# A change to a kernel

A Trainium2 kernel in raw Bass. Each change is traced through the code before it is run; then its result is given, and at the end why.

## The inputs

From the reference program:

~~~python
D_MODEL = 1024
BATCH = 1
SEQ = 256
DEPTH = 1
CHUNK = 64
LEFT_CHUNKS = 8
BAND = LEFT_CHUNKS + 1
N_HEADS = 16
HEAD_DIM = 64
D_ATTN = N_HEADS * HEAD_DIM
MAX_REL = 128
D_RNN = D_MODEL
N_RG_BLOCKS = 16
RG_BLOCK = D_RNN // N_RG_BLOCKS
CONV_W = 4
RG_C = 8.0
D_FF = ((8 * D_MODEL // 3 + 255) // 256) * 256
IN_COLS = 3 * D_ATTN + 2 * D_RNN + 2 * D_MODEL
EPS = 1e-6
NEG_INF = -1e30
DEPTH_2 = 2
N_MIXERS = 2
DN_HEADS = 8
DN_HEAD_DIM = 128
DN_DIM = DN_HEADS * DN_HEAD_DIM
DN_CONV = 4
DN_CHUNK = 64
DN_IN = 4 * DN_DIM + 2 * DN_HEADS
MB_HEADS = 8
MB_HEAD_DIM = D_MODEL // MB_HEADS
MB_DIM = MB_HEADS * MB_HEAD_DIM
MB_BLOCK = 256
MB_TOPK = 3
MB_QCHUNK = 16
D_FF_2 = 4 * D_MODEL
RMS_EPS = 1e-6
N_DN_LAYERS = (DEPTH_2 + 1) // 2
N_MB_LAYERS = DEPTH_2 // 2
_drawn_inputs = setup_inputs
def setup_inputs(seed=0):
    out = dict(first_inputs(seed))
    for name, value in second_inputs(seed + 1).items():
        if name != "x":
            out[name + "_2"] = value
    return out
def setup_inputs(seed=0):
    import zlib
    import numpy as np
    out = dict(_drawn_inputs(seed))
    spreads = {}
    factors = {'b_merge': 32.961,
     'conv_b': 2.708,
     'b_rg_r': 59.542,
     'b_rg_i': 39.567,
     'mix_norm_g_2': 2.701,
     'dn_out_norm_g_2': 5.394,
     'final_norm_g_2': 7.711,
     'mlp_norm_g_2': 8.0}
    for name, (base, spread) in spreads.items():
        noise = np.random.default_rng([zlib.crc32(name.encode()), seed]).standard_normal(out[name].shape)
        drawn = base * np.exp(spread * noise) if base else spread * noise
        out[name] = __import__('jax').numpy.asarray(drawn.astype(out[name].dtype))
    for name, factor in factors.items():
        out[name] = (out[name] * factor).astype(out[name].dtype)
    return out
~~~

## The kernel

This version passes the check below. Parts that the changes do not touch are left out, as marked.

~~~python
from contextlib import ExitStack
import concourse.bass as bass
from concourse import mybir
F32 = mybir.dt.float32
F32R = mybir.dt.float32r
ALU = mybir.AluOpType
ACT = mybir.ActivationFunctionType
AX_X = mybir.AxisListType.X
P = 128
D = 1024
TOK = 256
KB = D // P
TT = TOK // P
# ... lines 14 to 16 left out
KROWS = CW // D
# ... lines 18 to 20 left out
EPS = 1e-6
# ... lines 22 to 37 left out
        self.name, self.first, self.n = name, first, n
# ... lines 39 to 46 left out
        self.seg, self.j, self.i = seg, j, i
        self.base = seg.first + j
# ... lines 49 to 62 left out
def steps(eng, seg, body, head=0, tail=0):
    for j in range(head):
        body(Step(seg, j, None))
    turns = (seg.n - head - tail) // SLOTS
    at = head
    if turns >= 2:
        with eng.Fori(0, turns, 1) as i:
            for j in range(SLOTS):
                body(Step(seg, head + j, i))
        at += turns * SLOTS
    for j in range(at, seg.n):
        body(Step(seg, j, None))
class Chain:
# ... lines 76 to 81 left out
    def wait(self, eng, n=None):
        eng.wait_ge(self.sem, self.n if n is None else n)
def build(nc, a):
    seg = plan()
    K1 = 1024
    base = -(-nc.sbuf_base // 64) * 64
    def sb(name, shape, dt, kib):
        return nc.alloc_sbuf_tensor_at(name, shape, dt, offset=base + int(kib * K1) // 32 * 32)
    RC = sb("RC", [P, 4], F32, 111.3)
# ... lines 91 to 93 left out
    Z = 111.75
# ... lines 95 to 102 left out
    IDENT = sb("IDENT", [P, P], F32, 105)
    ONES = sb("ONES", [P, P], F32, 105.5)
    NALI = sb("NALI", [P, TOK], F32, 106)
# ... lines 106 to 109 left out
    EPSC = sb("EPSC", [P, 1], F32, 109.5)
# ... lines 111 to 119 left out
    GC = sb("GC", [P, 16], F32, 110.8)
    EGC = sb("EGC", [P, 16], F32, 110.9)
    BETA = sb("BETA", [P, 16], F32, 111)
    BEG = sb("BEG", [P, 8], F32, 111.1)
    LAST = sb("LAST", [P, 8], F32, 111.2)
# ... lines 125 to 142 left out
    HH = sb("HH", [P, 32, TOK], F32R, Z + 0)
    HL = sb("HL", [P, 32, TOK], F32R, Z + 32)
    SG = sb("SG", [P, SLOTS, 512], F32, Z + 64)
    HP = sb("HP", [P, SLOTS, 512], F32, Z + 70)
    UQ = sb("UQ", [P, 24, TOK + 3], F32, Z + 0)
# ... lines 148 to 157 stand in the diff
    LM = sb("LM", [P, 7, P], F32, Z + 91.5)
    SQK = sb("SQK", [P, KB, TOK], F32, Z + 64.5)
    TAP2 = sb("TAP2", [P, 2, TOK], F32, Z + 80.5)
    TX = sb("TX", [P, 8, P], F32, Z + 0)
    TY = sb("TY", [P, 16, P], F32, Z + 8)
# ... lines 163 to 165 left out
    VB = sb("VB", [P, 16, P], F32, 96)
    KD = sb("KD", [P, 8, P], F32, Z + 40.5)
# ... lines 168 to 171 left out
    OD = sb("OD", [P, KB, TOK], F32, Z + 16)
    DOH = sb("DOH", [P, KB, TOK], F32R, Z + 32.5)
    DOL = sb("DOL", [P, KB, TOK], F32R, Z + 8)
    OSQ = sb("OSQ", [P, KB, TOK], F32, Z + 56.5)
# ... lines 176 to 182 left out
    with ExitStack() as ctx:
        PS = ctx.enter_context(nc.psum_tensor("PS", [P, 8, 512], F32))
        def sem(name):
            return ctx.enter_context(nc.semaphore(name))
        raw_in = [sem(f"raw_in{s}") for s in range(SLOTS)]
        x_in = [sem(f"x_in{p}") for p in range(4)]
        piece_in = [sem(f"piece_in{p}") for p in range(6)]
        hi_done = sem("hi_done")
# ... lines 191 to 205 stand in the diff
        block = ctx.enter_context(nc.Block())
        def cols(w, c0, n=NCOL):
            return w.rearrange("(k p) n -> p k n", p=P)[:, :, bass.ds(c0, n)]
        def rows(w, r0):
            return w.rearrange("(k p) n -> p k n", p=P)[:, bass.ds(r0, KROWS), :]
        def source(name, rel):
            if name in ("xr", "qk", "v", "gr", "gab"):
                first = {"xr": 3072, "qk": 0, "v": 2048, "gr": 4096, "gab": 5120}[name]
# ... lines 214 to 273 left out
        def split_hi(act, st, ahead="next"):
# ... lines 275 to 281 left out
            act.activation(WH[:, k], RAW[:, k], ACT.Copy).then_inc(hi_done, 1)
        def split_lo(dve, st, ahead="next"):
# ... lines 284 to 288 left out
            dve.tensor_tensor(WL[:, k], RAW[:, k], WH[:, k].bitcast(F32), ALU.subtract).then_inc(lo_done, 1)
        def product(pe, out, wh, wl, xh, xl, start, stop):
            pe.matmul(out, wh, xh, start=start, stop=False, skip_group_check=True)
            pe.matmul(out, wh, xl, start=False, stop=False, skip_group_check=True)
            return pe.matmul(out, wl, xh, start=False, stop=stop, skip_group_check=True)
        def bank_free(pe, st):
            if st.i is not None or st.base >= SLOTS:
                pe.wait_ge(freed[st.slot], st.uses(-SLOTS))
        def order_of(pieces):
# ... lines 298 to 309 stand in the diff
                    pe.wait_ge(pieces[0], pieces[1] + k // 2 + 1)
                out = PS[:, st.slot, b * TOK:(b + 1) * TOK]
                part = slice(b * P, b * P + P)
                first = k == 0 and (pieces is None or b == 0)
                if tokens_out:
                    mm = product_t(pe, out, xh[:, k, part], xl[:, k, part], h[:, k], l[:, k], first, k == KB - 1)
                else:
                    mm = product(pe, out, h[:, k, part], l[:, k, part], xh[:, k], xl[:, k], first, k == KB - 1)
            mm.then_inc(mm_done, 1)
# ... lines 319 to 324 left out
        def multiply_wide(pe, st, pieces=None, between=None):
# ... lines 326 to 329 left out
            for n, (b, k) in enumerate(order_of(pieces)):
                if n == KB and between:
                    between()
                if pieces is not None and b == 0 and k % 2 == 0:
                    pe.wait_ge(pieces[0], pieces[1] + k // 2 + 1)
# ... lines 335 to 345 left out
        def multiply_rows(pe, st, ready):
# ... lines 347 to 350 left out
            first = st.i is None and st.j == 0
# ... lines 352 to 355 left out
            for k, b in order:
                xh = HH[:, bass.ds(st.rel * KROWS + k, 1), :].rearrange("p k t -> p (k t)")
                xl = HL[:, bass.ds(st.rel * KROWS + k, 1), :].rearrange("p k t -> p (k t)")
# ... lines 359 to 523 left out
        def attn_shift(dve, ch, n):
            moba = n >= 8
            dve.wait_ge(s_.scored, n + 1)
            for e, (h, *_) in enumerate(heads(n)):
                for t, w in ((0, P), (1, TOK)):
                    cols_ = slice(P * t, P * t + w)
                    if moba:
                        bias, out = NALI[:, TOK - w:TOK], dict(in0=NALI[:, TOK - w:TOK], in1=PS[:, 3 + e, cols_])
# ... lines 532 to 536 left out
            for e in range(2):
                for t, w in ((0, P), (1, TOK)):
                    ch.wait(dve, ch.n - 3)
                    ch(dve.tensor_reduce(out=NMX[:, 2 * e + t:2 * e + t + 1], in_=PR[:, e, P * t:P * t + w],
                                         axis=AX_X, op=ALU.max))
# ... lines 542 to 573 left out
        def attn_pv(pe, n):
# ... lines 575 to 579 left out
            for e, (_, _, _, vc, out) in enumerate(heads(n)):
                pt = turned_to(n)
                first, past, own = (queries(pt[:, e, P * b:P * b + P], n) for b in range(3))
# ... lines 583 to 590 left out
        def attn_oh(act, n):
            act.wait_ge(s_.pv_done, n + 1)
            b, ps = out_blocks(n)
            act.activation(OH[:, b], ps, ACT.Copy).then_inc(s_.oh_done, 1)
        def attn_ol(dve, n):
            dve.wait_ge(s_.oh_done, n + 1)
            b, ps = out_blocks(n)
            dve.tensor_tensor(OL[:, b], ps, OH[:, b].bitcast(F32), ALU.subtract).then_inc(s_.ol_done, 1)
        LEVELS = 6
        STEPS = 4 * LEVELS
        def halves(ap, n):
            w = 1 << (1 + n // 4)
            both = ap.rearrange("p s (b two w) -> p s b two w", two=2, w=w)
            return both[:, :, :, 0], both[:, :, :, 1]
        def packed(ap, n, systems_):
            w = 1 << (1 + n // 4)
# ... lines 607 to 615 stand in the diff
            return ap.rearrange("p (c t) -> p c t", c=2)
        def bank(st):
            return two(PS[:, st.slot, :])
        @block.sync
        def _(sp):
# ... lines 621 to 626 left out
            sp.wait_ge(s_.ext_ready, 1)
            sp.dma_start(ext_dram, EXT[:]).then_inc(s_.ext_out, 16)
            sp.wait_ge(s_.wri_zero, 1)
            sp.wait_ge(s_.pool, 2)
            for r, w in enumerate(("w_rg_r", "w_rg_i")):
                for e in range(2):
                    sp.dma_start(WRI[64 * e:64 * e + 64, r, :, 64 * e:64 * e + 64],
                                 a[w].rearrange("(j e) d f -> e d j f", e=2)[e]).then_inc(s_.wri_in, 16)
# ... lines 635 to 642 left out
        def _(pool):
# ... lines 644 to 650 left out
            pool.affine_select(out=IDENT[:], in_=IDENT[:], compare_op=ALU.not_equal, fill=1.0, base=0,
                               pattern=[[-1, P]], channel_multiplier=1).then_inc(s_.const, 1)
# ... lines 653 to 660 left out
            pool.affine_select(out=NALI[:], in_=NALI[:], compare_op=ALU.is_ge, fill=NEG, base=P,
                               pattern=[[-1, TOK]], channel_multiplier=1).then_inc(s_.const, 1)
# ... lines 663 to 691 left out
            pc.wait(pool)
# ... lines 693 to 697 left out
            for p in range(4):
                pool.wait_ge(s_.scanned, 2 * p + 2)
                blk = slice(2 * p, 2 * p + 2)
                pool.tensor_tensor(XN[:, blk], XN[:, blk], GR[:, blk], ALU.mult).then_inc(s_.hs_ready, 1)
# ... lines 702 to 705 left out
            pc(pool.memset(LM[:], 1.0))
            pc.wait(pool)
            pc(pool.affine_select(out=TRI[:], in_=TRI[:], compare_op=ALU.is_ge, fill=0.0, base=0,
                                  pattern=[[1, P]], channel_multiplier=-1))
            pc(pool.affine_select(out=NEGL[:], in_=NEGL[:], compare_op=ALU.is_gt, fill=NEG, base=0,
# ... lines 711 to 720 stand in the diff
                m = LM[:, l].rearrange("p (b c) -> p b c", c=w)
                pc(pool.affine_select(out=m, in_=m, compare_op=ALU.is_ge, fill=0.0, base=0,
                                      pattern=[[-w, P // w], [0, w]], channel_multiplier=1))
                pc.wait(pool)
                pc(pool.affine_select(out=m, in_=m, compare_op=ALU.is_ge, fill=0.0, base=w - 1,
                                      pattern=[[w, P // w], [0, w]], channel_multiplier=-1))
            norm_add(pool, pc, 1)
            add_rows(pool, seg["fo"])
            pool.wait_ge(mm_done, seg["fo"].first + seg["fo"].n)
            pc.wait(pool)
            pool.memset(UQ[:, :, 0:3], 0.0).then_inc(s_.uq_zero, 1)
            def last_tap(st):
# ... lines 733 to 740 left out
                pool.tensor_tensor(y, y, TAP2[:], ALU.add).then_inc(s_.tapped, 1)
            steps(pool, seg["dq"], lambda st: last_tap(st) if st.i is not None or st.j else None, head=3, tail=3)
            last_tap(Step(seg["dq"], seg["dq"].n, None))
            pool.wait_ge(s_.gc_done, 1)
            for g in range(4):
                r = slice(4 * g, 4 * g + 4)
                by = GC[:, r, None].to_broadcast([P, 4, P])
# ... lines 748 to 763 stand in the diff
                    ins = pool.tensor_copy(packed(AMF[(n // 4) % 2][:, 2 * g + e], n, 2), halves(pair(AM, n, e), n)[0])
                ins.then_inc(s_.amf_out, 1)
            pool.wait_ge(s_.amf_out, STEPS)
            pool.wait_ge(s_.rh_ready, 1)
            pool.wait_ge(s_.xl_ready, 12)
            pool.wait_ge(s_.ba_done, 1)
            pc(pool.tensor_tensor(H[:], H[:], RH[:, None, :].to_broadcast([P, KB, TOK]), ALU.mult))
            pc.wait(pool)
            pool.tensor_tensor(H[:], H[:], VEC[:, fg:fg + KB, None].to_broadcast([P, KB, TOK]), ALU.mult).then_inc(s_.h2, 1)
            pool.wait_ge(s_.zs_done, 4)
            pool.tensor_scalar(ZS[:], ZS[:], vec("dn_out_norm_g_2", 0), 1.0, ALU.mult, ALU.mult).then_inc(s_.zg_done, 1)
# ... lines 775 to 779 left out
        def hidden_hi(act, st, width, back=1):
            k = slot_of(st, -back)
            act.activation(hid(HH, st, width, back), HP[:, k, 0:width * TOK].rearrange("p (c t) -> p c t", c=width),
                           ACT.Copy).then_inc(s_.hh_done, 1)
        def hid(t, st, width, back):
            return t[:, bass.ds(st.rel_at(-back) * width, width), :]
        def hidden_lo(dve, st, width, earlier, back=1):
# ... lines 787 to 802 left out
        def _(act):
# ... lines 804 to 926 left out
            def tap0(st):
                for b in range(2):
                    blk = st.rel_at(-1) * 2 + b
                    act.activation(QKV[:, bass.ds(blk, 1), :], UQ[:, bass.ds(blk, 1), 0:TOK], ACT.Copy,
                                   scale=vec("dn_conv_w_2", blk)).then_inc(s_.tap0, 1)
            def silu(st):
                blk = QKV[:, bass.ds(st.rel_at(-3) * 2, 2), :]
                act.activation(blk, blk, ACT.Silu).then_inc(s_.silu_done, 1)
            def dq(st):
# ... lines 936 to 938 left out
                if st.i is None and st.j == 1:
                    act.wait_ge(s_.ba_done, 1)
                    for c in range(TT):
                        act.activation(BETA[:, 8 * c:8 * c + 8], PS[:, 3, 256 + 16 * c:264 + 16 * c], ACT.Sigmoid,
                                       scale=RC[:, c:c + 1]).then_inc(s_.beta_done, 1)
# ... lines 944 to 946 left out
                if st.i is None and st.j == 2:
                    act.wait_ge(s_.gc_done, 1)
                    act.activation(EGC[:], GC[:], ACT.Exp).then_inc(s_.sm_ready, 1)
# ... lines 950 to 957 left out
            for st in (Step(seg["dz"], j, None) for j in range(4)):
# ... lines 959 to 963 left out
                if st.j == 0:
                    act.activation(SQK[:], QKV[:, 8:16], ACT.Square).then_inc(s_.l2sq, 1)
                if st.j == 1:
                    act.activation(XN[:], QKV[:, 0:8], ACT.Square).then_inc(s_.l2sq, 1)
                if st.j <= 2:
                    act.wait_ge(s_.tapped, q.local(-3))
                    silu(q)
                if st.j >= 2:
                    for g in (2 * st.j - 4, 2 * st.j - 3):
# ... lines 973 to 990 stand in the diff
                    ins = act.activation(packed(YF[:, 2 * (n % 4) + e], n, 2), halves(pair(TY, n, e), n)[0], ACT.Copy)
                ins.then_inc(s_.yf_out, 1)
            pack_y(0)
            for n in range(STEPS):
# ... lines 995 to 997 left out
                act.wait_ge(s_.x_done, n + 1)
                if n >= 4:
                    act.wait_ge(s_.q_done, n - 3)
                act.activation(TX[:, 2 * g:2 * g + 2], two(PS[:, 2 + n % 2, 0:TOK]), ACT.Copy).then_inc(s_.x_out, 1)
# ... lines 1002 to 1015 stand in the diff
                def up(st):
                    split_hi(act, st)
                    if st.i is None and st.j == 1:
                        norm_root(act, 3 + 2 * layer)
# ... lines 1020 to 1046 left out
        def _(dve):
# ... lines 1048 to 1165 left out
            for st in (Step(seg["ro"], j, None) for j in range(4)):
                blk = slice(2 * st.j, 2 * st.j + 2)
# ... lines 1168 to 1189 left out
            def gated(st):
# ... lines 1191 to 1209 left out
            def taps(st):
                for t in range(2):
                    for b in range(2):
                        blk = st.rel_at(-1) * 2 + b
# ... lines 1214 to 1223 left out
            def dq(st):
# ... lines 1225 to 1227 left out
                if st.i is None and st.j == 1:
# ... lines 1229 to 1236 left out
                    ch.wait(dve)
                    dve.tensor_scalar(GT[:], GT[:], -1.0, None, ALU.mult).then_inc(s_.g_ready, 1)
                if st.i is None and st.j == 2:
                    dve.wait_ge(s_.gc_sum, 1)
                    dve.tensor_copy(GC[:], PS[:, 3, 320:336]).then_inc(s_.gc_done, 1)
                    dve.wait_ge(s_.sm_ready, 4)
# ... lines 1243 to 1250 left out
            def four(b):
                return PS[:, b, :].rearrange("p (n i) -> p n i", n=4)
            def exponents(g):
                r = slice(4 * g, 4 * g + 4)
# ... lines 1255 to 1302 stand in the diff
                if n >= 4:
                    dve.wait_ge(s_.q_done, n - 3)
                dve.tensor_tensor(P1[:, 2 * g:2 * g + 2], two(PS[:, n % 2, 0:TOK]),
                                  LM[:, 1 + n // 4, None, :].to_broadcast([P, 2, P]), ALU.mult).then_inc(s_.p1_out, 1)
            def take_off(n):
                g = n % 4
                upper = halves(TY[:, 4 * g:4 * g + 4], n)[1]
                dve.wait_ge(s_.q_done, n + 1)
                dve.tensor_tensor(upper, upper, packed(PS[:, 4 + n % 2, 0:TOK], n, 4), ALU.subtract).then_inc(s_.ty_out, 1)
            def read_turned(n):
# ... lines 1313 to 1330 stand in the diff
                dve.tensor_copy(VN[:, 4 * g:4 * g + 4], four(6 + g)).then_inc(s_.vn0_out, 1)
            for g in range(2):
                dve.wait_ge(s_.s_done, g + 1)
                dve.tensor_copy(ST[:, 4 * g:4 * g + 4], four(2 + g)).then_inc(s_.s_out, 1)
# ... lines 1335 to 1359 stand in the diff
                def square(st):
                    split_lo(dve, st)
                    if st.i is None and st.j == 2:
                        norm_scale(dve, ch, 3 + 2 * layer)
# ... lines 1364 to 1404 left out
        def _(pe):
            def times_x(m, tokens_out=False):
                def body(st):
                    if st.i is not None:
                        return multiply(pe, st, XH, XL, None, tokens_out)
                    multiply(pe, st, XH, XL, None if st.j else (s_.xl_ready, 4 * m), tokens_out,
                             between=lambda: norm_point(pe, m, 2 * st.j))
                    norm_point(pe, m, 2 * st.j + 1)
                return body
            def times_x_wide(m):
                def body(st):
                    if st.i is not None:
                        return multiply_wide(pe, st)
                    multiply_wide(pe, st, None if st.j else (s_.xl_ready, 4 * m),
                                  between=lambda: norm_point(pe, m, 2 * st.j))
# ... lines 1420 to 1456 left out
            steps(pe, seg["ao"], lambda st: multiply(pe, st, OH, OL))
            steps(pe, seg["ro"], lambda st: multiply(pe, st, XH, XL, (s_.y_done, 0) if st.j == 0 else None))
            steps(pe, seg["wo"], lambda st: multiply(pe, st, OH, OL, (s_.ml_done, 0) if st.j == 0 else None))
            steps(pe, seg["fi"], times_x_wide(1), head=3)
            rows_banks_free(pe, seg["fi"])
# ... lines 1462 to 1467 stand in the diff
                return mm
            def decay_rows(g):
                if g >= 2:
                    pe.wait_ge(s_.b_read, g - 1)
                pe.wait_ge(s_.gc_done, 1)
                rows_of(GC, 4 * g, 6 + g % 2).then_inc(s_.b_done, 1)
            def dq(st):
# ... lines 1475 to 1480 left out
                if st.i is None and st.j == 1:
                    for c in range(TT):
                        for k in range(KB):
                            mm = pe.matmul(PS[:, 3, 256 + 16 * c:384 + 16 * c].rearrange("p (r e) -> p r e", e=16),
                                           H[:, k, c * P:(c + 1) * P], WBA[:, k, None, :].to_broadcast([P, KB, 16]),
                                           start=(k == 0), stop=(k == KB - 1))
                    mm.then_inc(s_.ba_done, 1)
                if st.i is None and st.j == 2:
                    pe.wait_ge(s_.g_ready, 1)
                    pe.matmul(PS[:, 3, 320:336], TRI[:], GT[:], start=True, stop=True).then_inc(s_.gc_sum, 1)
            steps(pe, seg["dq"], dq, head=3, tail=3)
            for st in (Step(seg["dz"], j, None) for j in range(4)):
# ... lines 1493 to 1542 stand in the diff
            def level_p1(n):
                pe.wait_ge(s_.ty_out, n + 1)
# ... lines 1545 to 1552 stand in the diff
                mm.then_inc(s_.p1_done, 1)
            def level_q(n):
                pe.wait_ge(s_.p1_out, n + 1)
                pe.wait_ge(s_.x_out, n + 1)
# ... lines 1557 to 1564 stand in the diff
                mm.then_inc(s_.q_done, 1)
            def turn(u):
# ... lines 1567 to 1576 stand in the diff
                mm.then_inc(s_.tr_done, 1)
            for n in range(STEPS + 2):
                if n < STEPS:
                    level_p1(n)
# ... lines 1581 to 1591 stand in the diff
                mm.then_inc(s_.vn0, 1)
            for g in range(2):
                pe.wait_ge(s_.ty_out, 4 + 20 + g + 3)
                for e in range(4):
                    n = 4 * g + e
                    mm = pe.matmul(four(g)[:, e], KBT[:, n], TY[:, 8 + n], start=True, stop=True)
                mm.then_inc(s_.w_done, 1)
            for g in range(2):
                pe.wait_ge(s_.vn0_out, g + 1)
                pe.wait_ge(s_.x_out, STEPS)
                for e in range(4):
                    n = 4 * g + e
                    mm = pe.matmul(four(2 + g)[:, e], KD[:, n], VN[:, n], start=True, stop=True)
                mm.then_inc(s_.s_done, 1)
            for g in range(2):
                pe.wait_ge(s_.s_out, g + 1)
                pe.wait_ge(s_.w_out, g + 1)
                for e in range(4):
                    n = 4 * g + e
# ... lines 1611 to 1617 stand in the diff
                    out = PS[:, OB[u], e * TOK:(e + 1) * TOK]
                    pe.matmul(out[:, 0:P], VN[:, h], AT[:, h], start=True, stop=True, skip_group_check=True)
# ... lines 1620 to 1639 stand in the diff
                rows_banks_free(pe, seg[f"u{layer}"])
                steps(pe, w, lambda st: multiply_rows(pe, st, st.local(HBASE[f"u{layer}"])), head=1, tail=1)
            mlp(0)
            pe.wait_ge(s_.const, 3)
            for t in range(12):
                st = moba_step(t)
                multiply(pe, st, XH, XL, None if t else (s_.xl_ready, 16), tokens_out=t >= 8,
                         between=lambda: norm_point(pe, 4, 2 * t))
# ... lines 1648 to 1695 left out
~~~

## The check

Each version is built for the chip and then run in the instruction-level simulator with its race detector on. The run must end, and the outputs must be finite and agree with the reference within bounds. A version can fail by a data race, a semaphore race, a deadlock, NaN or inf, wrong values, a read of memory that it has not written, or a refusal by the build. The simulator fills memory that was never written with NaN and refuses most reads of bytes that still belong to an earlier tile.

## Change 1, to the kernel above

~~~diff
--- before.py
+++ after.py
@@ -148,10 +148,15 @@
     QKV = sb("QKV", [P, 24, TOK], F32, Z + 24.5)
     ZS = sb("ZS", [P, KB, TOK], F32, Z + 48.5)
     AM = sb("AM", [P, 16, P], F32, Z + 56.5)
-    CM = sb("CM", [P, 16, P], F32, Z + 64.5)
     AT = sb("AT", [P, 16, P], F32, Z + 72.5)
-    RNC = sb("RNC", [P, 32], F32, Z + 82.5)
-    RNS = sb("RNS", [P, 32], F32, Z + 82.75)
+    RNC = sb("RNC", [P, 16], F32, Z + 82.5)
+    RNS = sb("RNS", [P, 16], F32, Z + 82.6)
+    RK2 = sb("RK2", [P, 16], F32, Z + 82.7)
+    RK = sb("RK", [P, 16], F32, Z + 82.8)
+    BRK2 = sb("BRK2", [P, 16], F32, Z + 82.9)
+    BRK = sb("BRK", [P, 16], F32, Z + 83)
+    RNQ = sb("RNQ", [P, 16], F32, Z + 83.1)
+    ODD = sb("ODD", [P, 1], F32, 111.7)
     TRI = sb("TRI", [P, P], F32, Z + 90)
     NEGL = sb("NEGL", [P, P], F32, Z + 90.5)
     NEGU = sb("NEGU", [P, P], F32, Z + 91)
@@ -191,15 +196,15 @@
         lo_done = sem("lo_done")
         mm_done = sem("mm_done")
         freed = [sem(f"freed{s}") for s in range(SLOTS)]
-        names = """rows_scaled vec_in wri_in kq_done tr_done on2 tab_in ext_ready ext_out bias_in row_in out_done const wri_zero
+        names = """rows_scaled vec_in wri_in tr_done on2 tab_in ext_ready ext_out bias_in row_in out_done const wri_zero
           bias_masked sq_done sq_added sum_done sd_done second_in rc_ready
           rows_ready rh_ready xh_ready xl_ready rows_done h4 h2 prep gab_done sg_in zs_done xout scored
           shifted exped scaled turned pt_ready pv_done oh_done ol_done conv_done rg_done gates_done th_done
           ea_done mu_ready rt_done ri_done scanned gl_done hs_ready yh_done y_done mix_ready mh_done ml_done
           dve pool sg_done hp_done hh_done hl_done tap0 tap1 tap2 tap3 tapped silu_done ba_done beta_done
-          ey_done g_ready gc_sum gc_done sm_ready l2sq l2sum l2sd rnc unit_rows l2done b_done b_read dt_ready
-          d_done ab_done gk_done a_done at_done ct_done vt_out c_done p1_done p1_out q_done x_done x_out
-          amf_out yf_out ty_out zg_done vn0 vn0_out s_done s_out w_done w_out vn1 vn1_out o_done o_out osq osum osd
+          ey_done g_ready gc_sum gc_done sm_ready l2sq l2sum l2sd rnc brk rnq ty_even b_done b_read dt_ready
+          d_done ab_done gk_done a_done ct_done vt_out p1_done p1_out q_done x_done x_out
+          amf_out yf_out ty_out zg_done vn0 vn0_out s_done s_out w_done w_out vn1 vn1_out o_done o_out osq osum ostat osd
           orows gated uq_zero yy oo low_out hi_piece lo_piece sp_ready""".split()
         s = {n: sem(n) for n in names}
         s_ = type("Sems", (), s)
@@ -298,12 +303,14 @@
             if pieces is None:
                 return [(b, k) for b in range(2) for k in range(KB)]
             return [(b, k) for p in range(0, KB, 2) for b in range(2) for k in (p, p + 1)]
-        def multiply(pe, st, xh, xl, pieces=None, tokens_out=False, between=None):
+        def multiply(pe, st, xh, xl, pieces=None, tokens_out=False, between=None, beside=None):
             pe.wait_ge(lo_done, st.count())
             bank_free(pe, st)
             h = WH[:, st.slot].rearrange("p (k n) -> p k n", k=KB)
             l = WL[:, st.slot].rearrange("p (k n) -> p k n", k=KB)
             for n, (b, k) in enumerate(order_of(pieces)):
+                if n == 4 and beside:
+                    beside()
                 if n == KB and between:
                     between()
                 if pieces is not None and b == 0 and k % 2 == 0:
@@ -607,9 +614,10 @@
             return ap.rearrange("p (s b w) -> p s b w", s=systems_, w=w)
         def pair(t, n, e):
             return t[:, 4 * (n % 4) + 2 * e:4 * (n % 4) + 2 * e + 2]
-        UB = (3, 4, 6, 7, 0, 1, 2, 5)
+        UB = (6, 7, 3, 4)
         OB = (6, 7, 0, 1)
-        RB = (2, 3, 5, 6)
+        RB = (2, 3, 4, 5)
+        TURNS = 14
         def moba_step(t):
             return Step(seg["mq"], t, None) if t < 8 else Step(seg["mv"], t - 8, None)
         def two(ap):
@@ -711,10 +719,13 @@
                                   pattern=[[-1, P]], channel_multiplier=1))
             pc(pool.affine_select(out=NEGU[:], in_=NEGU[:], compare_op=ALU.is_ge, fill=NEG, base=0,
                                   pattern=[[1, P]], channel_multiplier=-1))
-            m = LM[:, 0].rearrange("p (b two) -> p b two", two=2)
-            pc(pool.memset(m[:, :, 1], 0.0))
+            first = LM[:, 0, 0:P // 2]
+            pc(pool.memset(first, 0.0))
             pc.wait(pool)
-            pc(pool.affine_select(out=m[:, :, 0], in_=m[:, :, 0], compare_op=ALU.is_equal, fill=0.0, base=-1,
+            pc(pool.affine_select(out=first, in_=first, compare_op=ALU.not_equal, fill=1.0, base=-1,
+                                  pattern=[[-2, P // 2]], channel_multiplier=1))
+            pc.wait(pool)
+            pc(pool.affine_select(out=first, in_=first, compare_op=ALU.not_equal, fill=-1.0, base=0,
                                   pattern=[[-2, P // 2]], channel_multiplier=1))
             for l in range(1, 7):
                 w = 1 << l
@@ -748,16 +759,15 @@
                 pool.wait_ge(s_.b_read, g + 1)
                 pool.tensor_tensor(AM[:, r], AM[:, r], by, ALU.add).then_inc(s_.dt_ready, 1)
                 pool.tensor_tensor(AT[:, r], AT[:, r], by, ALU.subtract).then_inc(s_.dt_ready, 1)
+            pool.wait_ge(s_.brk, 1)
             for g in range(4):
                 am = AM[:, 4 * g:4 * g + 4]
                 pool.wait_ge(s_.d_done, 2 * g + 1)
-                pool.tensor_tensor(am, am, BETA[:, 4 * g:4 * g + 4, None].to_broadcast([P, 4, P]), ALU.mult).then_inc(s_.ab_done, 1)
-            for g in range(4):
-                pool.wait_ge(s_.a_done, g + 1)
-                pool.tensor_tensor(CM[:, 4 * g:4 * g + 4], AM[:, 4 * g:4 * g + 4],
-                                   LM[:, 0, None, :].to_broadcast([P, 4, P]), ALU.mult).then_inc(s_.c_done, 1)
+                pool.tensor_tensor(am, am, BRK2[:, 4 * g:4 * g + 4, None].to_broadcast([P, 4, P]), ALU.mult).then_inc(s_.ab_done, 1)
             for n in range(STEPS):
                 g = n % 4
+                if n < 4:
+                    pool.wait_ge(s_.a_done, g + 1)
                 if n >= 8:
                     pool.wait_ge(s_.p1_done, n - 7)
                 for e in range(2):
@@ -973,18 +983,18 @@
                         for t, d in enumerate((AM, AT)):
                             act.wait_ge(s_.dt_ready, 2 * g + t + 1)
                             act.activation(d[:, 4 * g:4 * g + 4], d[:, 4 * g:4 * g + 4], ACT.Exp).then_inc(s_.d_done, 1)
-            for u in range(2):
-                act.wait_ge(s_.l2sum, u + 1)
-                act.activation(RNS[:, 16 * u:16 * u + 16], PS[:, 4 + u, 0:16], ACT.Sqrt, bias=EPSC[:]).then_inc(s_.l2sd, 1)
+            odd_even = TY[:].rearrange("p n (i two) -> p n i two", two=2)
+            act.activation(odd_even[:, :, :, 0], IDENT[:].rearrange("p (i two) -> p i two", two=2)[:, None, :, 0]
+                           .to_broadcast([P, 16, P // 2]), ACT.Copy).then_inc(s_.ty_even, 1)
+            act.wait_ge(s_.brk, 1)
+            act.activation(RK[:], RK2[:], ACT.Sqrt).then_inc(s_.l2sd, 1)
             for j in range(4):
                 zs = ZS[:, 2 * j:2 * j + 2]
                 st = Step(seg["dz"], j, None)
                 act.wait_ge(freed[st.slot], st.uses())
                 act.activation(zs, zs, ACT.Silu).then_inc(s_.zs_done, 1)
             def pack_y(n):
-                if n < 4:
-                    act.wait_ge(s_.ct_done, 4)
-                else:
+                if n >= 4:
                     act.wait_ge(s_.x_done, n - 3)
                 act.wait_ge(s_.ty_out, n + 1)
                 for e in range(2):
@@ -1002,14 +1012,26 @@
             for g in range(2):
                 act.wait_ge(s_.w_done, g + 1)
                 act.activation(NW[:, 4 * g:4 * g + 4], PS[:, g, :].rearrange("p (n i) -> p n i", n=4), ACT.Copy, scale=-1.0).then_inc(s_.w_out, 1)
-            for u in range(4):
-                act.wait_ge(s_.o_out, u + 1)
-                act.activation(OSQ[:, 2 * u:2 * u + 2], OD[:, 2 * u:2 * u + 2], ACT.Square).then_inc(s_.osq, 1)
-            act.wait_ge(s_.osum, 1)
-            act.activation(RNS[:, 0:16], PS[:, 4, 0:16], ACT.Sqrt, bias=EPSC[:], scale=1.0 / P).then_inc(s_.osd, 1)
-            for u in range(4):
+            def head_squares(u):
+                act.wait_ge(s_.o_done, u + 1)
+                act.activation(OSQ[:, 2 * u:2 * u + 2], two(PS[:, OB[u], :]), ACT.Square).then_inc(s_.osq, 1)
+            def head_roots(v):
+                r = slice(8 * v, 8 * v + 8)
+                act.wait_ge(s_.ostat, v + 1)
+                act.activation(RNS[:, r], RNS[:, r], ACT.Sqrt).then_inc(s_.osd, 1)
+            def head_high(u):
                 act.wait_ge(s_.on2, u + 1)
                 act.activation(DOH[:, 2 * u:2 * u + 2], OD[:, 2 * u:2 * u + 2], ACT.Copy).then_inc(s_.oo, 1)
+            head_squares(0)
+            head_squares(1)
+            head_roots(0)
+            head_squares(2)
+            head_squares(3)
+            head_high(0)
+            head_high(1)
+            head_roots(1)
+            head_high(2)
+            head_high(3)
             residual("do", 3)
             def mlp(layer):
                 sq = squares_ready(HBASE[f"u{layer}"])
@@ -1255,48 +1277,60 @@
                 dve.wait_ge(s_.b_done, g + 1)
                 ch(dve.tensor_tensor(AM[:, r], NEGL[:, None, :].to_broadcast([P, 4, P]), four(6 + g % 2), ALU.subtract))
                 dve.tensor_tensor(AT[:, r], NEGU[:, None, :].to_broadcast([P, 4, P]), four(6 + g % 2), ALU.add).then_inc(s_.b_read, 1)
+            def key_norms():
+                dve.wait_ge(s_.l2sum, 1)
+                ch(dve.tensor_scalar(RK2[:], PS[:, 4, 0:16], EPS, None, ALU.add))
+                ch.wait(dve)
+                ch(dve.reciprocal(RK2[:], RK2[:]))
+                ch.wait(dve)
+                ch(dve.tensor_tensor(BEG[:], BEG[:], RK2[:, 8:16], ALU.mult))
+                dve.tensor_tensor(BRK2[:], BETA[:], RK2[:], ALU.mult).then_inc(s_.brk, 1)
+            def query_norms():
+                odd = LM[:, 0, 0:P // 2]
+                ch(dve.tensor_reduce(out=ODD[:], in_=odd, axis=AX_X, op=ALU.add))
+                ch.wait(dve)
+                ch(dve.tensor_scalar(ODD[:], ODD[:], 0.5, 0.5, ALU.mult, ALU.add))
+                dve.wait_ge(s_.l2sum, 2)
+                dve.tensor_scalar(RNQ[:], PS[:, 5, 0:16], EPS * P, EPS * EPS * P, ALU.mult, ALU.add).then_inc(s_.rnq, 1)
+            def key_products(g):
+                r = slice(4 * g, 4 * g + 4)
+                if g < 2:
+                    dve.wait_ge(s_.d_done, 2 * g + 2)
+                    ch(dve.tensor_copy(LAST[:, r], AT[:, r, P - 1:P].rearrange("p n i -> p (n i)")))
+                dve.wait_ge(s_.gk_done, g + 1)
+                dve.wait_ge(s_.ab_done, g + 1)
+                dve.tensor_tensor(AM[:, r], AM[:, r], four(UB[g]), ALU.mult).then_inc(s_.a_done, 1)
             steps(dve, seg["dq"], dq, head=3, tail=3)
             for st in (Step(seg["dz"], j, None) for j in range(4)):
                 split_lo(dve, st)
                 if st.j == 0:
                     taps(Step(seg["dq"], seg["dq"].n, None))
+                if st.j == 2:
+                    query_norms()
+                if st.j == 3:
+                    for g in range(4):
+                        key_products(g)
                 dve.wait_ge(mm_done, st.count())
                 dve.tensor_tensor(ZS[:, 2 * st.j:2 * st.j + 2], bank(st), by_rows(2), ALU.mult).then_inc(freed[st.slot], 1)
                 if st.j < 2:
                     exponents(st.j + 2)
-            for u in range(2):
-                dve.wait_ge(s_.l2sd, u + 1)
-                dve.reciprocal(RNC[:, 16 * u:16 * u + 16], RNS[:, 16 * u:16 * u + 16]).then_inc(s_.rnc, 1)
+                if st.j == 1:
+                    key_norms()
             def systems(block_, g):
                 b = block_ + 4 * (g % 2)
                 return QKV[:, b:b + 4, (g // 2) * P:(g // 2) * P + P]
-            for u in range(8):
-                dve.wait_ge(s_.unit_rows, u + 1)
-                t = systems(8 if u < 4 else 0, u % 4)
-                dve.scalar_tensor_tensor(out=t, in0=t, scalar=1.0 if u < 4 else P ** -0.5, in1=four(UB[u]), op0=ALU.mult,
-                                         op1=ALU.mult).then_inc(s_.l2done, 1)
+            odd_columns = TY[:].rearrange("p n (i two) -> p n i two", two=2)[:, :, :, 1]
+            ch.wait(dve)
+            dve.wait_ge(s_.ty_even, 1)
             for g in range(4):
-                r = slice(4 * g, 4 * g + 4)
-                dve.wait_ge(s_.gk_done, g + 1)
-                dve.wait_ge(s_.ab_done, g + 1)
-                dve.tensor_tensor(AM[:, r], AM[:, r], four(UB[g]), ALU.mult).then_inc(s_.a_done, 1)
-            def attention(g):
-                r = slice(4 * g, 4 * g + 4)
-                dve.wait_ge(s_.d_done, 2 * g + 2)
-                if g < 2:
-                    ch(dve.tensor_copy(LAST[:, r], AT[:, r, P - 1:P].rearrange("p n i -> p (n i)")))
-                    ch.wait(dve)
-                dve.wait_ge(s_.kq_done, g + 1)
-                dve.tensor_tensor(AT[:, r], AT[:, r], four(UB[4 + g]), ALU.mult).then_inc(s_.at_done, 1)
-            ident4 = IDENT[:, None, :].to_broadcast([P, 4, P])
-            attention(0)
-            attention(1)
-            for g in range(4):
-                r = slice(4 * g, 4 * g + 4)
-                if g in (1, 2):
-                    attention(g + 1)
                 dve.wait_ge(s_.ct_done, g + 1)
-                dve.tensor_tensor(TY[:, r], ident4, four(UB[g]), ALU.subtract).then_inc(s_.ty_out, 1)
+                dve.scalar_tensor_tensor(out=odd_columns[:, 4 * g:4 * g + 4],
+                                         in0=four(UB[g]).rearrange("p n (i two) -> p n i two", two=2)[:, :, :, 1],
+                                         scalar=ODD[:], in1=LM[:, 0, None, 0:P // 2].to_broadcast([P, 4, P // 2]),
+                                         op0=ALU.add, op1=ALU.mult).then_inc(s_.ty_out, 1)
+            dve.wait_ge(s_.l2sd, 1)
+            ch(dve.tensor_tensor(BRK[:], BETA[:], RK[:], ALU.mult))
+            ch.wait(dve)
             def mask_product(n):
                 g = n % 4
                 dve.wait_ge(s_.p1_done, n + 1)
@@ -1313,18 +1347,21 @@
                 r = slice(4 * (n % 4), 4 * (n % 4) + 4)
                 dve.wait_ge(s_.tr_done, n + 1)
                 if n < 8:
-                    out, by = (VB[:, r], BETA[:, r]) if n < 4 else (KD[:, r], LAST[:, r]) if n < 6 else \
+                    out, by = (VB[:, r], BRK[:, r]) if n < 4 else (KD[:, r], LAST[:, r]) if n < 6 else \
                         (KBT[:, 4 * (n - 6):4 * (n - 6) + 4], BEG[:, 4 * (n - 6):4 * (n - 6) + 4])
                     dve.tensor_tensor(out, four(6 + n % 2), per_head(by), ALU.mult).then_inc(s_.vt_out, 1)
+                elif n < 12:
+                    dve.wait_ge(s_.d_done, 2 * (n - 8) + 2)
+                    dve.tensor_tensor(AT[:, r], AT[:, r], four(6 + n % 2), ALU.mult).then_inc(s_.vt_out, 1)
                 else:
-                    q = systems(0, n - 6)
+                    q = systems(0, n - 10)
                     dve.tensor_tensor(q, q, four(6 + n % 2), ALU.mult).then_inc(s_.vt_out, 1)
             for n in range(STEPS + 2):
                 if n < STEPS:
                     mask_product(n)
                 if n >= 2:
                     take_off(n - 2)
-                if n < 10:
+                if n < TURNS:
                     read_turned(n)
             for g in range(2):
                 dve.wait_ge(s_.vn0, g + 1)
@@ -1335,25 +1372,47 @@
             for g in range(2):
                 dve.wait_ge(s_.vn1, g + 1)
                 dve.tensor_copy(VN[:, 8 + 4 * g:12 + 4 * g], four(4 + g)).then_inc(s_.vn1_out, 1)
-            for u in range(4):
-                dve.wait_ge(s_.o_done, u + 1)
-                dve.tensor_copy(OD[:, 2 * u:2 * u + 2], two(PS[:, OB[u], :])).then_inc(s_.o_out, 1)
             dve.wait_ge(s_.zg_done, 1)
-            for u in range(4):
+            def head_gated(u):
                 blk = slice(2 * u, 2 * u + 2)
                 dve.wait_ge(s_.osq, u + 1)
-                dve.tensor_tensor(OD[:, blk], OD[:, blk], ZS[:, blk], ALU.mult).then_inc(s_.gated, 1)
-            dve.wait_ge(s_.osd, 1)
-            dve.reciprocal(RNC[:, 0:16], RNS[:, 0:16]).then_inc(s_.rnc, 1)
-            for u in range(4):
+                dve.tensor_tensor(OD[:, blk], ZS[:, blk], two(PS[:, OB[u], :]), ALU.mult).then_inc(s_.gated, 1)
+            def head_stats(v):
+                h = slice(4 * v, 4 * v + 4)
+                dve.wait_ge(s_.osum, 2 * v + 2)
+                dve.scalar_tensor_tensor(out=RNS[:, 8 * v:8 * v + 8].rearrange("p (h c) -> p h c", c=TT),
+                                         in0=PS[:, 4 + v, 0:8].rearrange("p (h c) -> p h c", c=TT), scalar=1.0 / P,
+                                         in1=RNQ[:].rearrange("p (c h) -> p h c", c=TT)[:, h],
+                                         op0=ALU.mult, op1=ALU.add).then_inc(s_.ostat, 1)
+            def head_inverse(v):
+                r = slice(8 * v, 8 * v + 8)
+                dve.wait_ge(s_.osd, v + 1)
+                dve.reciprocal(RNC[:, r], RNS[:, r]).then_inc(s_.rnc, 1)
+            def head_normed(u):
                 blk = slice(2 * u, 2 * u + 2)
                 dve.wait_ge(s_.gated, u + 1)
                 dve.wait_ge(s_.orows, u + 1)
                 dve.tensor_tensor(OD[:, blk], OD[:, blk], two(PS[:, RB[u], :]), ALU.mult).then_inc(s_.on2, 1)
-            for u in range(4):
+            def head_low(u):
                 blk = slice(2 * u, 2 * u + 2)
                 dve.wait_ge(s_.oo, u + 1)
                 dve.tensor_tensor(DOL[:, blk], OD[:, blk], DOH[:, blk].bitcast(F32), ALU.subtract).then_inc(s_.yy, 1)
+            head_gated(0)
+            head_gated(1)
+            head_stats(0)
+            head_inverse(0)
+            head_gated(2)
+            head_normed(0)
+            head_gated(3)
+            head_low(0)
+            head_normed(1)
+            head_stats(1)
+            head_inverse(1)
+            head_low(1)
+            head_normed(2)
+            head_normed(3)
+            head_low(2)
+            head_low(3)
             dve.wait_ge(s_.h2, 1)
             residual("do", 3)
             def mlp(layer):
@@ -1462,6 +1521,8 @@
             steps(pe, seg["fo"], lambda st: multiply_rows(pe, st, st.local(0, 2)), head=1, tail=1)
             def four(b):
                 return PS[:, b, :].rearrange("p (n i) -> p n i", n=4)
+            def tok(block_, n):
+                return QKV[:, block_ + n % 8, (n // 8) * P:(n // 8) * P + P]
             def rows_of(t, first, b):
                 for e in range(4):
                     mm = pe.transpose(four(b)[:, e], t[:, first + e:first + e + 1].to_broadcast([P, P]), IDENT[:])
@@ -1493,50 +1554,35 @@
                 multiply(pe, st, XH, XL)
                 if st.j == 0:
                     decay_rows(3)
-                if st.j in (1, 2):
-                    u = st.j - 1
+                if st.j < 2:
+                    u = st.j
                     pe.wait_ge(s_.l2sq, u + 1)
                     for n in range(16):
                         sq = (SQK, XN)[u][:, n % 8, (n // 8) * P:(n // 8) * P + P]
                         mm = pe.matmul(PS[:, 4 + u, n:n + P], sq, ONES[:], start=True, stop=True)
                     mm.then_inc(s_.l2sum, 1)
-            def tok(block_, n):
-                return QKV[:, block_ + n % 8, (n // 8) * P:(n // 8) * P + P]
+                if st.j == 2:
+                    pe.wait_ge(s_.b_read, 4)
+                    pe.wait_ge(s_.brk, 1)
+                    for g in range(4):
+                        for e in range(4):
+                            n = 4 * g + e
+                            mm = pe.matmul(four(UB[g])[:, e], tok(8, n), tok(8, n), start=True, stop=True)
+                        mm.then_inc(s_.gk_done, 1)
             for g in range(4):
-                pe.wait_ge(s_.rnc, 1)
-                pe.wait_ge(s_.dt_ready, 8)
-                rows_of(RNC, 4 * g, UB[g]).then_inc(s_.unit_rows, 1)
+                pe.wait_ge(s_.a_done, g + 1)
+                for e in range(4):
+                    mm = pe.transpose(four(UB[g])[:, e], AM[:, 4 * g + e], IDENT[:])
+                mm.then_inc(s_.ct_done, 1)
             for k in range(SLOTS):
                 pe.wait_ge(freed[k], uses_upto(seg["dz"], k))
-            for g in range(4):
-                pe.wait_ge(s_.rnc, 2)
-                rows_of(RNC, 16 + 4 * g, UB[4 + g]).then_inc(s_.unit_rows, 1)
-            for g in range(4):
-                pe.wait_ge(s_.l2done, g + 1)
-                for e in range(4):
-                    n = 4 * g + e
-                    mm = pe.matmul(four(UB[g])[:, e], tok(8, n), tok(8, n), start=True, stop=True)
-                mm.then_inc(s_.gk_done, 1)
-            def turn_c(g):
-                pe.wait_ge(s_.c_done, g + 1)
-                for e in range(4):
-                    mm = pe.transpose(four(UB[g])[:, e], CM[:, 4 * g + e], IDENT[:])
-                mm.then_inc(s_.ct_done, 1)
-            for g in range(4):
-                pe.wait_ge(s_.l2done, g + 5)
-                for e in range(4):
-                    n = 4 * g + e
-                    mm = pe.matmul(four(UB[4 + g])[:, e], tok(8, n), tok(0, n), start=True, stop=True)
-                mm.then_inc(s_.kq_done, 1)
-                if g:
-                    turn_c(g - 1)
-            turn_c(3)
+            pe.wait_ge(s_.rnq, 1)
             def level_x(n):
                 pe.wait_ge(s_.yf_out, n + 1)
                 if n >= 2:
                     pe.wait_ge(s_.x_out, n - 1)
-                else:
-                    pe.wait_ge(s_.at_done, 3)
+                elif n == 1:
+                    pe.wait_ge(s_.ty_out, 3)
                 for e in range(2):
                     mm = pe.transpose(PS[:, 2 + n % 2, P * e:P * e + P], YF[:, 2 * (n % 4) + e], IDENT[:])
                 mm.then_inc(s_.x_done, 1)
@@ -1545,8 +1591,6 @@
                 pe.wait_ge(s_.amf_out, n + 1)
                 if n >= 2:
                     pe.wait_ge(s_.p1_out, n - 1)
-                else:
-                    pe.wait_ge(s_.at_done, 2)
                 for e in range(2):
                     out = packed(PS[:, n % 2, P * e:P * e + P], n, 2)
                     mm = pe.matmul(out, AMF[(n // 4) % 2][:, 2 * (n % 4) + e], halves(pair(TY, n, e), n)[1], start=True, stop=True)
@@ -1557,8 +1601,7 @@
                 if n >= 2:
                     pe.wait_ge(s_.ty_out, n + 3)
                 else:
-                    pe.wait_ge(s_.ty_out, 2)
-                    pe.wait_ge(s_.at_done, 4)
+                    pe.wait_ge(s_.ty_out, 4)
                 for e in range(2):
                     i = 2 * (n % 4) + e
                     mm = pe.matmul(PS[:, 4 + n % 2, P * e:P * e + P], TX[:, i], P1[:, i], start=True, stop=True)
@@ -1567,10 +1610,15 @@
                 if u >= 2:
                     pe.wait_ge(s_.vt_out, u - 1)
                 else:
-                    pe.wait_ge(s_.ty_out, 3 + u)
+                    pe.wait_ge(s_.ty_out, 1 + u)
+                if u >= 12:
+                    pe.wait_ge(s_.sm_ready, 4)
+                    return rows_of(EGC, 4 * (u - 10), 6 + u % 2).then_inc(s_.tr_done, 1)
                 if u >= 8:
-                    pe.wait_ge(s_.sm_ready, 4)
-                    return rows_of(EGC, 4 * (u - 6), 6 + u % 2).then_inc(s_.tr_done, 1)
+                    for e in range(4):
+                        n = 4 * (u - 8) + e
+                        mm = pe.matmul(four(6 + u % 2)[:, e], tok(8, n), tok(0, n), start=True, stop=True)
+                    return mm.then_inc(s_.tr_done, 1)
                 for e in range(4):
                     n = 4 * (u % 4) + e
                     mm = pe.transpose(four(6 + u % 2)[:, e], tok(16 if u < 4 else 8, n), IDENT[:])
@@ -1581,11 +1629,11 @@
                     level_x(n)
                 if n >= 2:
                     level_q(n - 2)
-                if n < 10:
+                if n < TURNS:
                     turn(n)
             for g in range(2):
                 pe.wait_ge(s_.ty_out, 4 + 20 + g + 1)
-                pe.wait_ge(s_.vt_out, 10)
+                pe.wait_ge(s_.vt_out, TURNS)
                 for e in range(4):
                     n = 4 * g + e
                     mm = pe.matmul(four(6 + g)[:, e], TY[:, n], VB[:, n], start=True, stop=True)
@@ -1611,7 +1659,7 @@
                     pe.matmul(four(4 + g)[:, e], TY[:, 8 + n], VB[:, 8 + n], start=True, stop=False, skip_group_check=True)
                     mm = pe.matmul(four(4 + g)[:, e], NW[:, n], ST[:, n], start=False, stop=True, skip_group_check=True)
                 mm.then_inc(s_.vn1, 1)
-            for u in range(4):
+            def head_out(u):
                 pe.wait_ge(s_.vn1_out, u // 2 + 1)
                 for e in range(2):
                     h = 2 * u + e
@@ -1620,20 +1668,35 @@
                     pe.matmul(out[:, P:TOK], VN[:, 8 + h], AT[:, 8 + h], start=True, stop=False, skip_group_check=True)
                     mm = pe.matmul(out[:, P:TOK], ST[:, h], QKV[:, h, P:TOK], start=False, stop=True, skip_group_check=True)
                 mm.then_inc(s_.o_done, 1)
-            for u in range(4):
+            def head_sums(u):
                 pe.wait_ge(s_.osq, u + 1)
-                for h in (2 * u, 2 * u + 1):
+                for e in range(2):
                     for c in range(TT):
-                        mm = pe.matmul(PS[:, 4, 2 * h + c:2 * h + c + P], OSQ[:, h, c * P:(c + 1) * P], ONES[:], start=True, stop=True)
-            mm.then_inc(s_.osum, 1)
-            pe.wait_ge(s_.rnc, 3)
-            for u in range(4):
+                        at_ = 4 * (u % 2) + 2 * e + c
+                        mm = pe.matmul(PS[:, 4 + u // 2, at_:at_ + P], OSQ[:, 2 * u + e, c * P:(c + 1) * P], ONES[:], start=True, stop=True)
+                mm.then_inc(s_.osum, 1)
+            def head_rows(u):
+                pe.wait_ge(s_.rnc, u // 2 + 1)
                 for e in range(2):
                     for c in range(TT):
                         at_, n = e * TOK + c * P, 4 * u + 2 * e + c
                         mm = pe.transpose(PS[:, RB[u], at_:at_ + P], RNC[:, n:n + 1].to_broadcast([P, P]), IDENT[:])
                 mm.then_inc(s_.orows, 1)
-            steps(pe, seg["do"], lambda st: multiply(pe, st, DOH, DOL, (s_.yy, 0) if st.j == 0 else None))
+            def last_rows():
+                head_rows(2)
+                head_rows(3)
+            head_out(0)
+            head_out(1)
+            head_sums(0)
+            head_sums(1)
+            head_out(2)
+            head_out(3)
+            head_rows(0)
+            head_rows(1)
+            head_sums(2)
+            head_sums(3)
+            steps(pe, seg["do"], lambda st: multiply(pe, st, DOH, DOL, None if st.j else (s_.yy, 0),
+                                                     beside=None if st.j else last_rows))
             def mlp(layer):
                 steps(pe, seg[f"u{layer}"], times_x_wide(3 + 2 * layer), head=3)
                 w = seg[f"w{layer}"]
~~~

### Trace

1. The hunks in order.
- SBUF: `CM` goes; `RNC` and `RNS` shrink to [P,16]; `RK2`, `RK`, `BRK2`, `BRK`, `RNQ` (Z+82.7 to Z+83.1) and `ODD` (111.7) are added.
- Semaphores: `brk`, `rnq`, `ty_even`, `ostat` are added; `kq_done`, `unit_rows`, `l2done`, `at_done`, `c_done` go.
- `multiply` gains `beside`, called at n == 4.
- `UB=(6,7,3,4)`, `RB=(2,3,4,5)`, `TURNS=14`.
- Pool: `LM[:,0,0:64]` becomes a ±1 mask; `AM` is scaled by `BRK2`; the `AMF` packing waits on `a_done`.
- ACT: writes the even columns of `TY` and `RK`; `pack_y` loses its `ct_done` wait; `head_squares` reads PSUM; the head tail is interleaved.
- DVE: `key_norms`, `query_norms`, `key_products`, the odd columns of `TY`, `BRK`, 14 turns, the head tail.
- PE: norm sums one step earlier, key products at dz step 2, transposes of `AM`, changed level waits, the head tail, `last_rows`.

2. Do the new buffers overlap? Z+82.5 to Z+83.1 is 194.25 to 194.85 KiB, steps of 0.1 KiB, about 102 bytes. After rounding down to 32 the gap is at least 96 bytes, and each buffer needs 64. `TAP2` ends at Z+82.5. `ODD`: int(111.7·1024)=114380, rounded to 114368, ends at 114372; Z starts at 114432. Lines 91 to 93 are left out. No printed overlap.

3. Can the dz steps deadlock? PE step 0 waits `l2sq>=1` (ACT step 0) and raises `l2sum` to 1. DVE step 1 ends with `key_norms`, which waits `l2sum>=1` and raises `brk`. PE step 1 raises `l2sum` to 2; DVE step 2 consumes it. PE step 2 waits `b_read>=4` and `brk>=1`, both from DVE step 1. `key_products` at DVE step 3 waits `gk_done` (PE step 2) and `ab_done`. Pool raises `ab_done` after `brk` and `d_done`, which ACT raises at steps 2 and 3 after `dt_ready`. The `split_lo` that PE step 3 waits for precedes `key_products`, so PE step 3 is not held. The printed waits form no cycle.

4. Banks of the key products. Bank 6 and 7: last read by `exponents`, covered by `pe.wait_ge(s_.b_read, 4)`; the `ch(...)` read into `AM` is issued before the incrementing one on the same engine. Bank 4: read by `tensor_scalar(RK2...)`, which completes at `ch.wait` before `brk`. Bank 3: `GC` copy covered by `gc_done` in `decay_rows`; the `BETA` sigmoids sit upstream through left-out lines 1229 to 1236. The transposes rewrite `UB[g]` after `a_done>=g+1`, which the reader of that bank raises. Closed.

5. `key_products` drops the `ch.wait` after the `LAST` copy. Is `AT` overwritten too early? Its next write is `read_turned(8)`, and `ch.wait(dve)` before the `odd_columns` loop comes first. `ODD` is covered by the same wait. `BRK` waits `l2sd>=1` and is followed by `ch.wait`.

6. The early write of `TY`. `TY` at Z+8 to Z+16 lies inside `UQ` (24·259·4 = 24864 bytes, to Z+24.3). ACT issues the even-column copy after its dz loop, where `act.wait_ge(s_.tapped, q.local(-3))` runs for steps 0 to 2. The definition of `q` and the body of `last_tap` are left out, so the last value waited cannot be read. `silu` must cover all 24 blocks, each after its `tapped`, which points to the last tap being included. Even columns of `IDENT` broadcast over 16 systems give [P,16,64] on both sides.

7. Values of level 0. The mask is +1 at p=2j+1 and −1 at p=2j: `base=-1` fills where p−2j−1=0, `base=0` where p−2j=0. The row sum is +1 for odd p and −1 for even p, so `ODD` is 1 or 0. Odd column 2j+1 gets (AMᵀ+ODD)·mask. At p=2j+1 this is 1 plus the diagonal, zero under the strict `is_gt` mask of `NEGL`. At p=2j it is −AM[2j+1,2j]. This equals the old `ident4 − CMᵀ`. With raw keys, A' = β_i·rk_i²·decay·kkᵀ = D A D⁻¹ for D=diag(rk). `BRK` on V, `RK2` on `BEG` and raw `KD` agree with that. The output scale is absorbed by `RNQ` = EPS·P·(‖q‖²+EPS), which matches dropping rq and P^−0.5. Index order: `RNS` is (h,c), column 8v+2h'+c; `at_` = 4(u%2)+2e+c matches; `RNQ` (c,h) is rearranged.

8. Level banks. `level_p1` n=0,1 writes banks 0,1 after the `freed` waits. `level_x(0)` writes bank 2, also after `freed`; `level_x(1)` writes bank 3 after `ty_out>=3`, the read of UB[2]=3. `level_q(0)` writes bank 4 after `ty_out>=4`; bank 5 is covered by `pe.wait_ge(s_.rnq, 1)`. `turn(0)`, `turn(1)` write banks 6,7 after `ty_out>=1`, `>=2`. `turn(8..11)` reads `tok(0,n)` raw; `read_turned(12)` scales systems(0,2) after `tr_done>=13`. `vt_out` reaches 14. All closed. `TX` written by ACT at Z+0 to Z+4 follows as before.

9. Head tail, banks. `head_squares(u)` on ACT reads `OB[u]` after `o_done`; `head_gated(u)` reads it after `osq>=u+1`, so the two engines do not meet in one bank. `head_sums(0)` writes bank 4, last read by the `vn1_out` copy g=0, waited in `head_out(0)`. `head_sums(2)` writes bank 5, read by copy g=1, waited in `head_out(2)`. `head_rows(2)` writes bank 4 and `head_rows(3)` bank 5 after `rnc>=2`, which follows `ostat` 1 and 2 through `osd`. `head_rows(0)`, `(1)` write banks 2,3, last read by the `s_out` copies, waited earlier.

10. The `do` step bank. Step 0 issues its first matmuls into `PS[:, st.slot]` after `yy>=1`. Three `freed` slots (SG spans 6 KiB at 2 KiB each) give banks 0 to 2. `head_low(0)` follows `head_gated(2)`, `head_normed(0)` and `head_gated(3)` on DVE, with the `oo` wait between. `yy>=1` therefore implies `on2>=1`, closing bank 2. Banks 0,1: `head_gated(3)` is issued just before `head_low(0)`, whose completion raises `yy`. The Trainium skill, "PSUM — Partial Sum Buffer", states that the VectorE queue is strict FIFO. ACT's reads of banks 0,1 precede via `osq>=4`. `beside` at n=4: pieces k=0,1 are done; `rnc>=2` needs `osum>=4`, already issued. No cycle.

11. SBUF aliases in the tail. `DOL` (Z+8 to Z+16) overlays `TY`: `DOL[:,0:2]` covers `TY[:,0:4]`, read by `vn0`, long finished; `head_low(2)` and `(3)` follow `o_done`. `DOH` (Z+32.5 to Z+40.5) overlays `QKV` blocks 8 to 15, the keys, finished by the turns. `OSQ` at Z+56.5 overlays `AM`, finished. `OD` (Z+16 to Z+24) can be written by `head_gated(0)` before `head_out(2)` and `(3)` run; the old `OD` copy also waited only `o_done>=u+1`. The places of `VN`, `ST`, `NW`, `KBT` are left out. `head_high(0)` now writes `DOH[:,0:2]` when `o_done>=4` is known from `head_squares(3)`. `head_low(0)` follows `head_gated(3)`, which waits `osq>=4`, so all `head_out` reads are complete.

12. Same-engine reads. `head_normed` waits `gated`; `head_inverse` waits `osd`. `head_stats` rewrites `RNS` with no earlier user left. `RNQ` is written far earlier and reaches `head_stats` through PE's `rnq` wait and `osum`. `key_norms` reads `BEG`, written in left-out lines, with `ch.wait` calls before, and `BETA`, whose wait is left out. Each new DVE operation has at most one PSUM input.

13. Weighing. No printed line gives a certain fault. The riskiest new accesses are the early `TY` write over `UQ`, resting on the `tapped` wait, and bank 3 reused at dz step 2. The forecast is a pass.

Verdict before the run: it passes the check (chance of passing: 62 in 100).

### Result

The version passed the check. It also gave the right result on a Trainium2 chip.

## Why change 1 passed

A near version failed with a data race:

~~~text
PsumBankConflict: PSUM bank conflict (core 0): Activation READ(PS) and the earlier DVE READ(PS) both use PSUM bank 6, partitions 0-31, and nothing orders them: the earlier instruction is DVE instruction #611 and engine Activation is only synchronized with DVE instructions through #609.
Prior Instruction I-3873 : DVE TensorTensor wait:S[o_done]>=1 out=[dt.float32@OD_135_set:[[2048, 128], [1, 512]]] in=[dt.float32@ZS_106_set:[[2048, 128], [1, 512]], dt.float32@PS_set+3072:[[4096, 128], [1, 512]]] op=AluOpType.mult  update:S[gated]++1
[cut]
~~~

From that version to this one:

~~~diff
--- before.py
+++ after.py
@@ -1376,5 +1376,5 @@
             def head_gated(u):
                 blk = slice(2 * u, 2 * u + 2)
-                dve.wait_ge(s_.o_done, u + 1)
+                dve.wait_ge(s_.osq, u + 1)
                 dve.tensor_tensor(OD[:, blk], ZS[:, blk], two(PS[:, OB[u], :]), ALU.mult).then_inc(s_.gated, 1)
             def head_stats(v):
~~~

The change gives each output bank two readers. `head_squares(u)` on ScalarE now reads `two(PS[:, OB[u], :])` directly, and `head_gated(u)` on VectorE reads the same bank. Before the change only the VectorE copy read it, and the square was taken from `OD` in SBUF after `o_out`.

The Trainium skill, "PSUM — Partial Sum Buffer", gives the rule: two engines on one bank × quadrant at once raise `PSUM_COLLISION`, reads against reads included, and colliding readers mostly get wrong data. The message applies the same rule.

The line that keeps it right is `dve.wait_ge(s_.osq, u + 1)` in `head_gated`. `osq` is raised by the completion of the ScalarE square, which itself waits `o_done >= u + 1`. The order on each bank is therefore TensorE write, ScalarE read, VectorE read.

The near version waited `s_.o_done` instead, so one increment released both readers. Its message names I-3873: wait `S[o_done]>=1`, output `OD`, inputs `ZS` and `PS_set+3072`, update `gated`. That is `head_gated(0)`, and 3072 = 6·512 is bank 6, `OB[0]`. The Activation read is not named; the repaired wait puts `head_squares(0)`, the printed ScalarE read of bank 6, before this instruction, and the conflict is gone. No chip run of the near version is shown.

The trace in hindsight. Step 9 decided it: `head_gated(u)` reads `OB[u]` only after `osq>=u+1`. Step 13 ranked the early `TY` write and bank 3 as riskiest and left out this shared read, which the near version broke.

Steps that rested on left-out lines or a guess: 2 (neighbours of `ODD`), 4 (`BETA` reads of bank 3), 6 (`q`, `last_tap`), 8 (`TX` "as before"), 10 (three slots inferred from `SG`), 11 (places of `VN`, `ST`, `NW`, `KBT`), 12 (`BEG`, `BETA`). The pass shows the race detector found no fault there, nor at banks 0 and 1; the chip run gave the right result.

To carry over. When a change removes a PSUM-to-SBUF copy and lets ScalarE and VectorE both read the bank, check that one reader waits on the other reader's completion semaphore. Both waiting on the matmul's semaphore leaves the two reads unordered.
